# A change to a kernel

A Trainium2 kernel in raw Bass. Each change is traced through the code before it is run; then its result is given, and at the end why.

## The inputs

From the reference program:

~~~python
D_MODEL = 1024
BATCH = 1
SEQ = 256
DEPTH = 2
GRID_W = 64
CTX_LEN = 256
N_HEADS = 16
N_KV_HEADS = 4
HEAD_DIM = 64
GROUP = N_HEADS // N_KV_HEADS
ROPE_THETA = 10000.0
Q_BLOCK = 128
CONV_WIDTH = 3
SC_WIDTH = D_MODEL
DN_HEADS = 8
DN_DIM = 128
DN_CHUNK = 64
D_FF = 2816
N_BRANCH = 3
N_SUB = 3
EPS = 1e-6
ATT_Q = N_HEADS * HEAD_DIM
ATT_KV = N_KV_HEADS * HEAD_DIM
DN_W = DN_HEADS * DN_DIM
BRANCH_W = ATT_Q
SPLIT_SIZES = (ATT_Q, ATT_KV, ATT_KV, SC_WIDTH, SC_WIDTH, SC_WIDTH, 3 * DN_W, DN_W, DN_HEADS, DN_HEADS, DN_HEADS, DN_HEADS, N_BRANCH * D_MODEL)
D_IN_PROJ = ATT_Q + 2 * ATT_KV + 3 * SC_WIDTH + 4 * DN_W + 4 * DN_HEADS + N_BRANCH * D_MODEL
kernel_name = 'hybrid_dit_gqa_shortconv_gdn_macaron'
_drawn_inputs = setup_inputs
def setup_inputs(seed: int = 0) -> dict:
    key = jax.random.key(seed)
    ks = jax.random.split(key, 24)
    f32 = jnp.float32
    D = D_MODEL
    def nrm(k, shape, scale):
        return jax.random.normal(k, shape, f32) * scale
    dt = jnp.exp(jax.random.uniform(ks[17], (DEPTH, 2, DN_HEADS), f32, math.log(1e-3), math.log(1e-1)))
    return {
        'x': nrm(ks[0], (BATCH, SEQ, D), 1.0),
        'c': nrm(ks[1], (BATCH, D), 1.0),
        'ctx': nrm(ks[2], (BATCH, CTX_LEN, D), 1.0),
        'c_ctx': nrm(ks[3], (D,), 1.0),
        'w_ada': nrm(ks[4], (DEPTH, D, 3 * N_SUB * D), 0.5 * D ** -0.5),
        'b_ada': nrm(ks[5], (DEPTH, 3 * N_SUB * D), 0.02),
        'norm_g': 1.0 + nrm(ks[6], (DEPTH, N_SUB, D), 0.05),
        'ffn_w1': nrm(ks[7], (DEPTH, 2, D, D_FF), D ** -0.5),
        'ffn_w3': nrm(ks[8], (DEPTH, 2, D, D_FF), D ** -0.5),
        'ffn_w2': nrm(ks[9], (DEPTH, 2, D_FF, D), D_FF ** -0.5),
        'w_in': nrm(ks[10], (DEPTH, D, D_IN_PROJ), D ** -0.5),
        'b_in': nrm(ks[11], (DEPTH, D_IN_PROJ), 0.02),
        'q_norm_g': 1.0 + nrm(ks[12], (DEPTH, HEAD_DIM), 0.05),
        'k_norm_g': 1.0 + nrm(ks[13], (DEPTH, HEAD_DIM), 0.05),
        'sc_conv': nrm(ks[14], (DEPTH, CONV_WIDTH, SC_WIDTH), CONV_WIDTH ** -0.5),
        'dn_conv': nrm(ks[15], (DEPTH, CONV_WIDTH, 3 * DN_W), CONV_WIDTH ** -0.5),
        'dn_a_log': jnp.log(jax.random.uniform(ks[16], (DEPTH, 2, DN_HEADS), f32, 1.0, 16.0)),
        'dn_dt_bias': dt + jnp.log(-jnp.expm1(-dt)),
        'dn_norm_g': 1.0 + nrm(ks[18], (DEPTH, DN_DIM), 0.05),
        'w_br': nrm(ks[19], (DEPTH, N_BRANCH, BRANCH_W, D), BRANCH_W ** -0.5),
        'w_out': nrm(ks[20], (DEPTH, D, D), D ** -0.5),
        'final_norm_g': 1.0 + nrm(ks[21], (D,), 0.05),
    }
def setup_inputs(seed=0):
    import zlib
    import numpy as np
    out = dict(_drawn_inputs(seed))
    spreads = {}
    factors = {'ctx': 2.742, 'b_in': 4.514, 'q_norm_g': 8.0, 'k_norm_g': 8.0, 'dn_norm_g': 7.252}
    for name, (base, spread) in spreads.items():
        noise = np.random.default_rng([zlib.crc32(name.encode()), seed]).standard_normal(out[name].shape)
        drawn = base * np.exp(spread * noise) if base else spread * noise
        out[name] = __import__('jax').numpy.asarray(drawn.astype(out[name].dtype))
    for name, factor in factors.items():
        out[name] = (out[name] * factor).astype(out[name].dtype)
    return out
~~~

## The kernel

This version passes the check below. Parts that the changes do not touch are left out, as marked.

~~~python
from contextlib import ExitStack, contextmanager
import numpy as np
import concourse.bass as bass
from concourse import mybir
D = 1024
KT = D // 128
SEQ, CTX = 256, 256
T = CTX + SEQ
TC = T // 128
DEPTH = 2
HD = 64
NH, NKV = 16, 4
DNH = 8
DFF = 2816
FT = DFF // 128
EPS = 1e-6
# ... lines 17 to 26 left out
V_HEAD = 14
HV = 13
V_CONV = V_HEAD + DNH * HV
CV = 6
# ... lines 31 to 38 left out
C_ID, C_OFF, C_ONE, C_BLK, C_PERM = 0, 128, 256, 384, 512
C_LV = 640
C_NM = C_LV + 7 * 128
# ... lines 42 to 48 stand in the diff
HBN = 48
ADA_GROUPS = 18
LEADS = 4
def plan():
    at, blk = {}, 0
    def take(key, nblocks):
        nonlocal blk
        at[key] = (blk, blk)
# ... lines 57 to 60 left out
        at[key] = (groups, n)
# ... lines 62 to 86 left out
    for g, b, lead in steps:
# ... lines 88 to 95 left out
def build(nc, stream, h_in, vecs_in, rows_in, wab_in, consts_in, gcd, out):
# ... lines 97 to 99 left out
    P = plan()
    NB = P["blocks"]
    ctx = ExitStack()
    with ctx:
        def sb(name, shape, dt=f32):
            return ctx.enter_context(nc.sbuf_tensor(name, shape, dt))
        def sem(name):
            return ctx.enter_context(nc.semaphore(name))
# ... lines 108 to 111 left out
        uh = sb("uh", [128, KT, T], f32r)
        ul = sb("ul", [128, KT, T], f32r)
# ... lines 114 to 116 left out
        cst = sb("cst", [128, NC])
# ... lines 118 to 127 left out
        tab = sb("tab", [128, DNH, HBN])
# ... lines 129 to 132 left out
        scr_r = sb("scr_r", [128, 3, 2 * 512], f32r)
# ... lines 134 to 138 left out
        bank = [ctx.enter_context(nc.psum_tensor(f"bank{i}", [128, 512], f32)) for i in range(8)]
        wab = m[:, 0:KT * 32]
        m3 = m[:, :].rearrange("p (k t) -> p k t", k=KT)
        ident = cst[:, C_ID:C_ID + 128]
        ones = cst[:, C_ONE:C_ONE + 128]
        def s_(a, n):
            return scr[:, a:a + n]
        nsq = s_(0, 1024).rearrange("p (a t) -> p a t", a=2)
        nvar, nrs = s_(1024, 512), s_(1536, 512)
        nacc = s_(2048, 512)
        nut = m[:, 1024:3072].rearrange("p (a t) -> p a t", a=4)
# ... lines 150 to 156 stand in the diff
        gate = s_(3084, 512)
        ktok = s_(3596, 512)
        vtok = s_(4108, 512)
        Gs = s_(4620, 512)
        KQs = s_(5132, 512)
        St = s_(5644, 512).rearrange("p (b d e) -> p b d e", b=2, d=2)
# ... lines 163 to 165 left out
        hsq = s_(4620, 1024).rearrange("p (d t) -> p d t", d=2)
        hrs = s_(0, 1024).rearrange("p (d t) -> p d t", d=2)
        DT = m[:, 0:1024].rearrange("p (d t) -> p d t", d=2)
        Qt = m[:, 1024:2048].rearrange("p (d t) -> p d t", d=2)
        eo = Qt
        AT = m[:, 2048:3072].rearrange("p (d t) -> p d t", d=2)
        IT = m[:, 3072:4096].rearrange("p (d t) -> p d t", d=2)
# ... lines 173 to 179 stand in the diff
        asq, ars = s_(4096, 512), s_(4608, 512)
        asw, ax = s_(5120, 512), s_(5632, 512)
        axs = (ax, kraw[:, :])
        Pb = s_(4096, 2048).rearrange("p (n a t) -> p n a t", n=2, a=2)
        PT = gcr
        c4 = s_(0, 512)
# ... lines 186 to 189 left out
        raw_in = [sem(f"raw_in{j}") for j in range(4)]
        hi_ready, lo_ready, panel_done = sem("hi_ready"), sem("lo_ready"), sem("panel_done")
        pair_done = [sem("pair_done0"), sem("pair_done1")]
        consts_loaded, vecs_loaded, h_loaded, wab_loaded = (sem(n) for n in (
            "consts_loaded", "vecs_loaded", "h_loaded", "wab_loaded"))
        setup_act, setup_dve = sem("setup_act"), sem("setup_dve")
        ada_in = [sem(f"ada_in{k}") for k in range(8)]
        ada_used = sem("ada_used")
        ada_row, ada_turned, mod_ready = (sem(n) for n in ("ada_row", "ada_turned", "mod_ready"))
        res_ready, norm_gain, aff_ready = sem("res_ready"), sem("norm_gain"), sem("aff_ready")
        sq_added = sem("sq_added")
# ... lines 201 to 207 stand in the diff
            "gct_ready", "gct_turned", "gct_copied", "gcd_stored", "gcr_loaded"))
        E = {n: sem(n) for n in (
            "hv_ready", "hb_ready", "hgc_ready", "pre_ready", "tap_ready", "conv_ready", "silu_ready", "hsq_ready",
            "l2_sum", "l2_var", "l2_rstd", "kn_ready", "qn_ready", "k_turned", "v_turned", "ktok_ready", "vtok_ready",
# ... lines 212 to 216 left out
        dve_step, act_step = sem("dve_step"), sem("act_step")
        A = {n: sem(n) for n in (
            "a_x", "a_sq", "a_sum", "a_var", "a_rstd", "a_norm", "a_swap", "a_done", "a_vx", "a_vturn", "a_vtok",
            "s_sum", "s_max", "s_exp", "s_scaled", "s_turned", "s_pt", "s_pv", "att_hi", "att_low")}
        C = {n: sem(n) for n in ("c_vec", "c_p4", "c_out", "c_hi", "c_ready", "br_gate", "mh_ready", "mx_ready")}
        out_ready, out_stored = sem("out_ready"), sem("out_stored")
# ... lines 223 to 252 left out
        def lead(l, j):
            if j == 1:
                return P[("ada1", l, 0)][0]
            g0, rides = P[("rides", l, j // 2, 0)]
            return g0 if rides else None
# ... lines 258 to 260 left out
        FIRST = ([(t, j) for j0 in (0, 2) for t in range(4) for j in (j0, j0 + 1)],
# ... lines 262 to 360 left out
        def _(act):
            steps = Steps(act, act_step)
            def split(B, j):
                if isinstance(B, int) and B >= NB:
                    return
                act.wait_ge(raw_in[j], 16 * (B + 1))
                if not (isinstance(B, int) and B == 0):
                    act.wait_ge(panel_done, 4 * (B - 1) + j + 1)
                act.activation(whi[:, j, :], raw[:, j, :], ACT.Copy).then_inc(hi_ready, 1)
# ... lines 370 to 382 left out
            def ada_evac(g, row=arow):
                act.wait_ge(ada_used, 4 * g + 4)
                have(act, ada_turned, g)
                act.activation(row, bank[4][:, 0:256], ACT.Copy).then_inc(ada_row, 1)
# ... lines 387 to 431 left out
            def ffn(l, f):
# ... lines 433 to 435 left out
                if f == 1 and l + 1 < DEPTH:
                    act.wait_ge(C["mx_ready"], 8 * (l + 1))
                    act.dma_start(wab, wab_in[:, (l + 1) * KT * 32:(l + 2) * KT * 32]).then_inc(wab_reloaded, 16)
                for p, tiles in enumerate(PIECES):
                    B0, G0 = P[("up", l, f, p)]
                    g0, rides = P[("rides", l, f, p)]
                    act.wait_ge(panel_done, 4 * B0)
                    def step(i, first):
# ... lines 444 to 446 left out
                        for k in range(2):
# ... lines 448 to 450 left out
                            act.wait_ge(panel_done, 4 * B + 2 * k + 1)
# ... lines 452 to 455 left out
                            act.activation(bh[:, ds(2 * i + k, 1), c0:T].rearrange("p a t -> p (a t)"), hbuf[:, k, c0:T],
                                           ACT.Copy).then_inc(hid_hi, 1)
# ... lines 458 to 464 left out
                        last_residual(B0, G0, 3 * l + 1 + 2 * f)
                        continue
# ... lines 467 to 485 stand in the diff
                act.activation(SM[:, 768:832], SM[:, 576:640], ACT.Exp).then_inc(ab_exp, 1)
            def prep_in(l, b, n):
                s0 = 1 if l == DEPTH - 1 else 0
                j = (1, 0, 2)[n]
                a = s0 if j == 0 else 0
                act.wait_ge(E["hv_ready"], l * DNH + b + 1)
                act.wait_ge(panel_done, 4 * (P[("head", l)][0] + b) + (3 if j == 2 else 2))
                act.activation(pre[:, j, a:2, 1:257], bank[j][:, :].rearrange("p (s t) -> p s t", s=2)[:, a:2, :], ACT.Identity,
                               bias=hv[:, j:j + 1]).then_inc(E["pre_ready"], 1)
            def prep_tap(l, b, n):
                s0 = 1 if l == DEPTH - 1 else 0
                j = (1, 0, 2)[n]
                a = s0 if j == 0 else 0
                act.wait_ge(E["pre_ready"], 3 * (l * DNH + b) + n + 1)
                if j == 0:
                    wait(act, E["qt_ready"], 2 * (l * DNH + b))
                x = kraw[:, :] if j == 1 else qkv[:, j, :]
                y = x.rearrange("p (s t) -> p s t", s=2)[:, a:2, :]
                act.activation(y, pre[:, j, a:2, 0:256], ACT.Identity, scale=hv[:, 4 + 3 * j:5 + 3 * j]).then_inc(E["tap_ready"], 1)
# ... lines 505 to 508 left out
            def prep_silu(l, b, n):
                c0 = CTX if l == DEPTH - 1 else 0
                o = l * DNH + b
                j = (1, 0, 2)[n]
                a = c0 if j == 0 else 0
                x = kraw if j == 1 else qkv[:, j, :]
                act.wait_ge(E["conv_ready"], 3 * o + n + 1)
                act.activation(x[:, a:T], x[:, a:T], ACT.Silu).then_inc(E["silu_ready"], 1)
                if j != 2:
                    act.wait_ge(E["silu_ready"], 3 * o + n + 1)
                    wait(act, E["it_ready"], 2 * o)
                    act.activation(hsq[:, n, a:T], x[:, a:T], ACT.Square).then_inc(E["hsq_ready"], 1)
# ... lines 521 to 538 left out
            def output_and_front(l, b, output, front):
                c0 = CTX if l == DEPTH - 1 else 0
                o, f = l * DNH + b - 1, l * DNH + b
                def low_a(d):
                    act.wait_ge(E["at_ready"], 2 * f + d + 1)
                    act.activation(ATr[:, d, :], AT[:, d, :], ACT.Copy).then_inc(E["atr_ready"], 1)
                if output:
                    act.wait_ge(E["o_sum"], o + 1)
                    act.activation(eo[:, 0, c0:T], bank[6][:, c0:T], ACT.Square).then_inc(E["osq_ready"], 1)
                if front:
                    act.wait_ge(E["v_turned"], f + 1)
                    act.activation(vtok, bank[2][:, :], ACT.Copy).then_inc(E["vtok_ready"], 1)
                    act.wait_ge(E["k_turned"], f + 1)
                    act.activation(ktok, bank[5][:, :], ACT.Copy).then_inc(E["ktok_ready"], 1)
                if output:
                    act.wait_ge(E["on_var"], o + 1)
                    rsqrt(eo[:, 1, c0:T], eo[:, 1, c0:T], E["on_rstd"])
                if front:
                    act.wait_ge(E["kq_sum"], f + 1)
                    act.activation(KQs[:, c0:T], bank[3][:, c0:T], ACT.Copy).then_inc(E["kq_ready"], 1)
                    low_a(0)
                    low_a(1)
                if output:
                    act.wait_ge(E["on_ready"], o + 1)
                    act.activation(bh[:, ds(b - 1, 1), c0:T].rearrange("p a t -> p (a t)"), gate[:, c0:T],
                                   ACT.Copy).then_inc(E["bh_ready"], 1)
            def head(l, b, follow):
# ... lines 566 to 608 left out
                    decays(l, b)
                    gate_in(l, b)
# ... lines 611 to 630 stand in the diff
                gate_in(l, 0)
                output_and_front(l, 0, False, True)
                split(B0 + 1, 2)
# ... lines 634 to 638 left out
            def branch(l, r):
# ... lines 640 to 643 left out
                def step(i):
                    B = B0 + i
                    for k in range(2):
# ... lines 647 to 651 left out
                        act.wait_ge(panel_done, 4 * B + 2 * k + 1)
# ... lines 653 to 734 left out
            def conv(l):
                B0, G0 = P[("conv", l)]
                c0 = CTX if l == DEPTH - 1 else 0
                with steps.loop(0, 2, 0) as i:
                    B = B0 + 3 * i
                    n0 = 8 * l + 4 * i
                    for t in range(4):
                        q = 3 * t
                        split(B + q // 4 + 1, q % 4)
                        act.wait_ge(panel_done, 4 * B + q + 1)
# ... lines 745 to 751 left out
                        act.activation(bh[:, ds(4 * i + t, 1), c0:T].rearrange("p a t -> p (a t)"), cz[:, t % 2, c0:T],
                                       ACT.Copy).then_inc(C["c_hi"], 1)
            def project_out(l):
                B0, G0 = P[("out", l)]
                c0 = CTX if l == DEPTH - 1 else 0
                act.wait_ge(panel_done, 4 * B0)
                have(act, pair_done[1], G0)
                for t in range(KT):
                    act.activation(uh[:, t, c0:T], m3[:, t, c0:T], ACT.Copy).then_inc(C["mh_ready"], 1)
# ... lines 761 to 767 left out
            for g in range(2, LEADS):
                ada_evac(g)
            act.wait_ge(ada_turned, 1 + LEADS)
            act.dma_start(wab, wab_in[:, 0:KT * 32]).then_inc(wab_loaded, 16)
            for l in range(DEPTH):
                norm(3 * l, l, 0)
# ... lines 774 to 780 stand in the diff
                attention(l)
                branch(l, 1)
                conv(l)
# ... lines 784 to 790 left out
        def _(dve):
            steps = Steps(dve, dve_step)
            stt = dve.scalar_tensor_tensor
            def split(B, j):
                if isinstance(B, int) and B >= NB:
                    return
                dve.wait_ge(hi_ready, 4 * B + j + 1)
                dve.tensor_tensor(wlo[:, j, :], raw[:, j, :], whi[:, j, :].bitcast(f32), ALU.subtract).then_inc(lo_ready, 1)
            for s in (*pair_done, mod_ready, E["head_ready"], C["c_out"]):
                dve.sem_inc(s, 1)
            dve.memset(cstat[:, :, :], 0.0).then_inc(setup_dve, 1)
            def ada_mod(g, l, local):
                have(dve, ada_turned, g + 1)
                b0 = l * NVL + V_ADA + 4 * local
                bias = vec[:, ds(b0, 4)].rearrange("p (a b) -> p a b", b=1).broadcast_to([128, 4, 2])
                dve.tensor_tensor(mod[:, ds(4 * g, 4), :], bank[5][:, 0:8].rearrange("p (a b) -> p a b", b=2), bias,
                                  ALU.add).then_inc(mod_ready, 1)
            def norm_var(n):
                c0 = norm_conds(n)
                dve.wait_ge(sq_used, 2 * n + 2)
                dve.tensor_scalar(nvar[:, c0:T], bank[6][:, c0:T], 1.0 / D, EPS, ALU.mult, ALU.add).then_inc(var_ready, 1)
# ... lines 812 to 869 left out
            def ffn(l, f):
                c0 = CTX if l == DEPTH - 1 and f == 1 else 0
                tile0 = (2 * l + f) * FT
                for p, tiles in enumerate(PIECES):
# ... lines 874 to 876 left out
                    def step(i, first):
                        B, G, n0 = B0 + i, G0 + i, tile0 + 2 * i
                        for k in range(2):
# ... lines 880 to 883 left out
                            dve.wait_ge(panel_done, 4 * B + 2 * k + 2)
                            dve.tensor_tensor(hbuf[:, k, c0:T], sil[:, k, c0:T], bank[2 * k + 1][:, c0:T],
                                              ALU.mult).then_inc(pair_done[k], 1)
                            split(B + 1, 2 * k + 1)
                            dve.wait_ge(hid_hi, n0 + k + 1)
                            dve.tensor_tensor(bl[:, ds(2 * i + k, 1), c0:T].rearrange("p a t -> p (a t)"), hbuf[:, k, c0:T],
                                              bh[:, ds(2 * i + k, 1), c0:T].rearrange("p a t -> p (a t)").bitcast(f32),
                                              ALU.subtract).then_inc(hid_ready, 1)
# ... lines 892 to 903 left out
                        last_residual(B0, G0, 3 * l + 1 + 2 * f, c0)
                    else:
                        with dve.Fori(0, 2) as i:
# ... lines 907 to 918 stand in the diff
                steps.do(dve.tensor_tensor(q3(960), ps[:, :, 16:32], row(R_AB + 16, 16), ALU.add))
                steps.sync()
# ... lines 921 to 926 stand in the diff
                steps.sync()
# ... lines 928 to 940 stand in the diff
                steps.do(dve.tensor_tensor(q(768), q(768), q(832), ALU.mult))
                steps.sync()
                for kind, src in ((HB_G, 384), (HB_GC, 448), (HB_NEG, 640), (HB_BETA, 832), (HB_KD, 768), (HB_TOT, 704)):
                    for d in range(2):
                        dst = tab[:, :, (kind * 2 + d) * 4:(kind * 2 + d) * 4 + 4]
# ... lines 946 to 955 stand in the diff
                have(dve, pair_done[1], G0 + b)
                for j in range(3):
# ... lines 958 to 961 left out
            def prep_conv(l, b, n):
                c0 = CTX if l == DEPTH - 1 else 0
                s0 = c0 // CTX
                o = l * DNH + b
                j = (1, 0, 2)[n]
                a = s0 if j == 0 else 0
                dve.wait_ge(E["hv_ready"], o + 1)
                dve.wait_ge(E["tap_ready"], 3 * o + n + 1)
                x = kraw[:, :] if j == 1 else qkv[:, j, :]
                y = x.rearrange("p (s t) -> p s t", s=2)[:, a:2, :]
                tap = lambda i: hv[:, 4 + 3 * j + i:5 + 3 * j + i]
# ... lines 973 to 988 stand in the diff
                dve.tensor_tensor(qkv[:, 1, :], kraw[:, :], hrs[:, 0, :], ALU.mult).then_inc(E["kn_ready"], 1)
            def q_norm(l, b):
                c0 = CTX if l == DEPTH - 1 else 0
                o = l * DNH + b
                dve.wait_ge(E["l2_rstd"], 2 * o + 2)
                stt(out=qkv[:, 0, c0:T], in0=qkv[:, 0, c0:T], scalar=128 ** -0.5, in1=hrs[:, 1, c0:T],
# ... lines 995 to 999 left out
                    dve.tensor_copy(hgc[:, :], tab[:, ds(b, 1), 8 * HB_GC:8 * HB_GC + 8].rearrange("p a n -> p (a n)")).then_inc(E["hgc_ready"], 1)
# ... lines 1001 to 1008 left out
            def output_and_front(l, b, output, front):
# ... lines 1010 to 1051 left out
            def head(l, b, follow):
# ... lines 1053 to 1087 left out
                for s in range(TC):
                    for d in range(2):
                        c = chunk(d, s)
                        if s:
                            dve.wait_ge(E["ks_sum"], 6 * o + 2 * (s - 1) + d + 1)
                            stt(out=Rr[:, d, :], in0=bank[4 + d][:, 0:128], scalar=hb[:, hcol(HB_NEG, d, c)],
                                in1=vtok[:, 128 * c:128 * c + 128], op0=ALU.mult, op1=ALU.add).then_inc(E["r_ready"], 1)
# ... lines 1095 to 1106 left out
                    if s < TC - 1:
                        for d in range(2):
# ... lines 1109 to 1112 left out
                            else:
                                dve.wait_ge(E["s_ready"], 6 * o + 2 * (s - 1) + d + 1)
                                stt(out=St[:, s % 2, d, :], in0=St[:, (s - 1) % 2, d, :], scalar=hb[:, hcol(HB_TOT, d, c)],
                                    in1=state_bank(d, follow), op0=ALU.mult, op1=ALU.add).then_inc(E["s_ready"], 1)
                    if s == 1:
                        split(B + 1, 2)
                output_and_front(l, b, True, follow)
# ... lines 1120 to 1132 stand in the diff
                split(B0 + 1, 2)
                with steps.loop(1, DNH - 1, HSTEPS) as b:
                    head(l, b, True)
# ... lines 1136 to 1138 left out
            def branch(l, r):
# ... lines 1140 to 1143 left out
                def step(i):
                    B = B0 + i
                    for k in range(2):
# ... lines 1147 to 1154 left out
                        dve.wait_ge(panel_done, 4 * B + 2 * k + 2)
                        dve.wait_ge(C["br_gate"], n0 + 2 * i + k + 1)
                        mt = m3[:, ds(2 * i + k, 1), c0:T].rearrange("p a t -> p (a t)")
                        if r == 0:
                            dve.tensor_tensor(mt, sil[:, k, c0:T], bank[2 * k + 1][:, c0:T], ALU.mult).then_inc(pair_done[k], 1)
# ... lines 1160 to 1229 left out
            def conv(l):
# ... lines 1231 to 1237 left out
                with steps.loop(0, 2, 4 * 4 - 2) as i:
# ... lines 1239 to 1242 left out
                    for t in range(4):
# ... lines 1244 to 1271 left out
                        dve.wait_ge(panel_done, 4 * B + q + 3)
                        z = cz[:, t % 2, :]
                        stt(out=z[:, c0:T], in0=bank[(q + 2) % 4][:, c0:T], scalar=v(2), in1=cy[:, c0:T],
                            op0=ALU.add, op1=ALU.mult).then_inc(C["c_out"], 1)
# ... lines 1276 to 1278 left out
                        if t == 1:
                            ins.then_inc(pair_done[0], 1)
                        elif t == 3:
                            ins.then_inc(pair_done[1], 1)
                        else:
                            steps.do(ins)
            def project_out(l):
                B0, G0 = P[("out", l)]
                c0 = CTX if l == DEPTH - 1 else 0
                for t in range(KT):
                    dve.wait_ge(C["mh_ready"], 8 * l + t + 1)
                    dve.tensor_tensor(ul[:, t, c0:T], m3[:, t, c0:T], uh[:, t, c0:T].bitcast(f32), ALU.subtract).then_inc(C["mx_ready"], 1)
# ... lines 1291 to 1294 left out
            for g in range(2):
                ada_mod(g, 0, g)
            norm_var(0)
            for g in range(2, LEADS):
                ada_mod(g, 0, g)
            for l in range(DEPTH):
# ... lines 1301 to 1307 stand in the diff
                branch(l, 1)
                conv(l)
                branch(l, 2)
# ... lines 1311 to 1315 left out
        def _(pe):
            mm = pe.matmul
            def panel(B, j, xh, xl, c0, kts=KT, ready=None, lo=0, hi=None):
                hi = 3 * kts if hi is None else hi
                if lo == 0:
                    pe.wait_ge(lo_ready, 4 * B + j + 1)
                w = lambda t, a: a[:, j, 128 * t:128 * t + 128]
                for n in range(lo, hi):
                    t, r = n // 3, n % 3
                    if ready is not None and r == 0:
                        pe.wait_ge(ready[0], ready[1] + t + 1)
                    a, x = ((whi, xh), (whi, xl), (wlo, xh))[r]
                    last = mm(bank[j][:, c0:T], w(t, a), x[:, t, c0:T], start=n == 0, stop=n == 3 * kts - 1)
                if hi == 3 * kts:
                    last.then_inc(panel_done, 1)
            def pair_free(G, j):
                if j % 2 == 0:
                    have(pe, pair_done[j // 2], G)
            def ada_pair(g, k):
                for s in range(2):
# ... lines 1336 to 1344 left out
                    for kk in range(2):
                        for half in range(2):
                            at = 32 * (2 * kk + half)
# ... lines 1348 to 1350 left out
            def ada_turn(g, row=arow):
                have(pe, ada_row, g + 1)
                have(pe, mod_ready, g)
                for t in range(2):
                    last = mm(bank[5][:, 4 * t:4 * t + 4], row[:, 128 * t:128 * t + 128], cst[:, C_SEL:C_SEL + 4], start=True, stop=True)
                last.then_inc(ada_turned, 1)
# ... lines 1357 to 1389 left out
            def first_panels(B, G, c0s, n, order):
                for t, j in order:
                    if t == 0:
                        pair_free(G, j)
                    panel(B, j, uh, ul, c0s[j], ready=(u_ready, 8 * n) if j == 0 else None, lo=3 * t, hi=3 * t + 3)
            def ffn(l, f, n):
                c0 = CTX if l == DEPTH - 1 and f == 1 else 0
                tile0 = (2 * l + f) * FT
                for p, tiles in enumerate(PIECES):
                    B0, G0 = P[("up", l, f, p)]
                    g0, rides = P[("rides", l, f, p)]
                    def step(i, first):
                        B, G = B0 + i, G0 + i
# ... lines 1403 to 1423 left out
                    first_down(B0, G0, c0, tiles, tile0)
                    for i in range(2):
                        for j in range(0 if i else 2, 4):
# ... lines 1427 to 1440 stand in the diff
                g = SM[:, 384:448].rearrange("p (c n) -> p c n", c=TC)
                for c in range(TC):
                    for d in range(2):
                        mm(bank[7][:, 128 + 16 * c + 8 * d:136 + 16 * c + 8 * d], cst[:, C_CUM + 128 * d:C_CUM + 128 * d + 128],
# ... lines 1445 to 1447 left out
            def projections(l, b, issued, follow):
                B0, G0 = P[("head", l)]
                c0 = CTX if l == DEPTH - 1 else 0
                B, G = B0 + b, G0 + b
                at_ = [issued]
                def project(n):
                    n = n if follow else min(n, 96 - at_[0])
                    while n:
                        k_, at = at_[0] // 24, at_[0] % 24
                        k = min(n, 24 - at)
                        j, nxt = k_ % 4, k_ // 4
                        if at == 0:
                            pair_free(G + nxt, j)
                        all_tokens = j in (1, 2) or (not follow if nxt == 0 else isinstance(b, int) and b == DNH - 1)
                        panel(B + nxt, j, uh, ul, 0 if all_tokens else c0, lo=at, hi=at + k)
                        at_[0] += k
                        n -= k
                return project
            def output_and_front(l, b, output, front, project):
# ... lines 1467 to 1471 left out
                if front:
                    pe.wait_ge(E["silu_ready"], 3 * f + 3)
                    for c in range(TC):
                        last = pe.transpose(bank[2][:, sl(c)], qkv[:, 2, sl(c)], ident)
                    last.then_inc(E["v_turned"], 1)
                if output:
                    pe.wait_ge(E["osq_ready"], o + 1)
# ... lines 1479 to 1485 stand in the diff
                last.then_inc(E["gram"], 1)
                for c in range(TC):
                    last = pe.transpose(bank[5][:, sl(c)], qkv[:, 1, sl(c)], ident)
                last.then_inc(E["k_turned"], 1)
                project(fill[0])
# ... lines 1491 to 1508 left out
            def head(l, b, follow):
                c0 = CTX if l == DEPTH - 1 else 0
                project = projections(l, b, 48, follow)
# ... lines 1512 to 1531 left out
                for v in range(7):
                    fill = 3
# ... lines 1534 to 1560 left out
                for s in range(TC):
# ... lines 1562 to 1567 left out
                    for d in range(2):
# ... lines 1569 to 1575 left out
                        mm(bank[4 + d][:, 128:256], XTf[:, d, sl(c)], r, start=True, stop=True).then_inc(E["y_sum"], 1)
                    project(2)
                    for d in range(2):
                        c = chunk(d, s)
                        if s < TC - 1:
# ... lines 1581 to 1583 left out
                            mm(state_bank(d, follow), ktok[:, sl(c)], vd[:, d, :], start=True, stop=True).then_inc(E["ds_sum"], 1)
                    for d in range(2):
# ... lines 1586 to 1595 left out
                        last = mm(bank[6][:, sl(c)], vn[:, d, :], IT[:, d, sl(c)], start=first[0],
                                  stop=False, skip_group_check=True)
                        first[0] = False
                    project(1)
# ... lines 1600 to 1627 stand in the diff
                head(l, DNH, False)
            def branch(l, r, ready):
                B0, G0 = P[("br", l, r)]
# ... lines 1631 to 1669 left out
            def attention(l):
# ... lines 1671 to 1674 left out
                for j in range(10):
                    B, at = B0 + j // 4, j % 4
# ... lines 1677 to 1713 left out
                def pv(n):
# ... lines 1715 to 1719 left out
                    for b in ((kind,) if kind else (0, 1)):
                        for kt in range(4 if kind else 2):
                            for a in range(2):
                                at = 128 * (kt if kind else 2 * b + kt)
# ... lines 1724 to 1767 left out
def _tables():
# ... lines 1769 to 1787 left out
    ang = np.concatenate([(t // GW).astype(np.float32)[:, None] * inv, (t % GW).astype(np.float32)[:, None] * inv], 1)
    cos, sin = np.cos(ang).T, np.sin(ang).T
    c[:, C_COS:C_COS + 256] = np.tile(cos, (4, 1))
    c[:, C_SIN:C_SIN + 256] = np.tile(np.concatenate([-sin, sin]), (2, 1))
    for kk in range(2):
# ... lines 1793 to 1798 stand in the diff
    return np.concatenate([np.arange(64 * x, 64 * x + 64) for x in heads])
def _panels(w):
    k, mm = w.shape
    p = w.reshape(k // 128, 128, mm // 128, 128).transpose(2, 1, 0, 3)
# ... lines 1803 to 1805 left out
def _stream(w_ada, ffn_w1, ffn_w3, ffn_w2, w_in, w_br, w_out):
    P = plan()
# ... lines 1808 to 1815 left out
    for g in range(DEPTH * ADA_GROUPS):
        at = 4 * (P["blocks"] + g)
        s[at:at + 4] = ada(g)
    qo = _q_order()
    for l in range(DEPTH):
        wi = w_in[l]
        for f in range(2):
            at = 0
# ... lines 1824 to 1850 left out
def _vectors(c, c_ctx, b_ada, norm_g, b_in, q_norm_g, k_norm_g, sc_conv, dn_conv, dn_norm_g, final_norm_g):
    v = np.zeros((128, NV), np.float32)
    for l in range(DEPTH):
# ... lines 1854 to 1860 left out
        for n in range(DNH):
            at = V_HEAD + HV * n
# ... lines 1863 to 1866 left out
        for n in range(KT):
            at = V_CONV + CV * n
# ... lines 1869 to 1907 left out
~~~

## The check

Each version is built for the chip and then run in the instruction-level simulator with its race detector on. The run must end, and the outputs must be finite and agree with the reference within bounds. A version can fail by a data race, a semaphore race, a deadlock, NaN or inf, wrong values, a read of memory that it has not written, or a refusal by the build. The simulator fills memory that was never written with NaN and refuses most reads of bytes that still belong to an earlier tile.

## Change 1, to the kernel above

~~~diff
--- before.py
+++ after.py
@@ -42,7 +42,8 @@
 C_CUM = C_NM + 256
 C_COS, C_SIN = C_CUM + 256, C_CUM + 512
 C_SEL = C_CUM + 768
-NC = C_SEL + 4
+C_S4 = C_SEL + 4
+NC = C_S4 + 32
 R_AB, R_DT, R_AL = 0, 32, 48
 NR = 64
 HB_G, HB_GC, HB_NEG, HB_BETA, HB_KD, HB_TOT = range(6)
@@ -150,7 +151,8 @@
         sil = s_(3072, 1024).rearrange("p (a t) -> p a t", a=2)
         hbuf = s_(4096, 1024).rearrange("p (a t) -> p a t", a=2)
         arow, arow_mixer = s_(5120, 256), m[:, 3072:3328]
-        SM = s_(5120, 1024)
+        SM = m[:, 2048:3072]
+        abT = m[:, 1536:2048]
         ada_slots = [adaw[:, 0, :], adaw[:, 1, :], *(m[:, 1024 * k:1024 * k + 1024] for k in range(4)), s_(2560, 1024), s_(3584, 1024)]
         pre = s_(0, 3 * 516).rearrange("p (j s t) -> p j s t", j=3, s=2)
         qkv = s_(1548, 1536).rearrange("p (j t) -> p j t", j=3)
@@ -173,7 +175,6 @@
         eg = gcr
         ATr, XT, Pm = (scr_r[:, k, :].rearrange("p (d t) -> p d t", d=2) for k in range(3))
         X = ATr
-        wabh, wabl = scr_r[:, 0, 0:256], scr_r[:, 0, 256:512]
         kT = s_(0, 1024).rearrange("p (a t) -> p a t", a=2)
         vt = s_(1024, 1024).rearrange("p (a c f) -> p a c f", a=2, c=TC)
         qx = s_(2048, 2048).rearrange("p (a t) -> p a t", a=4)
@@ -201,7 +202,7 @@
         sq_ready, sq_used, var_ready, rstd_ready, ut_ready, uh_ready, u_ready = (sem(n) for n in (
             "sq_ready", "sq_used", "var_ready", "rstd_ready", "ut_ready", "uh_ready", "u_ready"))
         sil_ready, hid_hi, hid_ready = sem("sil_ready"), sem("hid_hi"), sem("hid_ready")
-        wab_reloaded, wab_hi, wab_lo = sem("wab_reloaded"), sem("wab_hi"), sem("wab_lo")
+        wab_reloaded, ab_acc, ab_flat = sem("wab_reloaded"), sem("ab_acc"), sem("ab_flat")
         ab_sum, ab_z, ab_exp, g_ready, gc_sum, gc_exp, tab_ready = (sem(n) for n in (
             "ab_sum", "ab_z", "ab_exp", "g_ready", "gc_sum", "gc_exp", "tab_ready"))
         gct_ready, gct_turned, gct_copied, gcd_stored, gcr_loaded = (sem(n) for n in (
@@ -467,19 +468,17 @@
                     with act.Fori(0, 2) as i:
                         for j in range(4):
                             split(B0 + i + 1, j)
-            def ab(l):
-                if l:
-                    act.wait_ge(wab_reloaded, 16 * l)
-                else:
-                    act.wait_ge(wab_loaded, 32)
-                act.activation(wabh, wab, ACT.Copy).then_inc(wab_hi, 1)
-                ada_evac(lead(l, 1), arow_mixer)
+            def ab_rows(l):
+                act.wait_ge(ab_acc, l + 1)
+                act.activation(abT, bank[6][:, :], ACT.Copy).then_inc(ab_flat, 1)
+            def ab_rates(l):
                 act.wait_ge(ab_z, 2 * l + 1)
                 act.activation(SM[:, 128:192], SM[:, 64:128], ACT.Exp)
                 act.activation(SM[:, 192:256], SM[:, 960:1024], ACT.Exp, scale=-1.0)
                 steps.do(act.activation(SM[:, 256:272], rows[:, l, R_AL:R_AL + 16], ACT.Exp))
                 steps.sync()
                 act.activation(SM[:, 320:384], SM[:, 128:192], ACT.Ln, bias=1.0).then_inc(ab_exp, 1)
+            def ab_decays(l):
                 act.wait_ge(ab_z, 2 * l + 2)
                 act.activation(SM[:, 640:704], SM[:, 448:512], ACT.Exp)
                 act.activation(SM[:, 704:768], SM[:, 512:576], ACT.Exp)
@@ -611,20 +610,29 @@
                 output_and_front(l, b, True, follow)
             def heads(l):
                 B0 = P[("head", l)][0]
-                act.wait_ge(panel_done, 4 * B0)
+                ada_evac(lead(l, 1), arow_mixer)
+                ab_rows(l)
+                prep_in(l, 0, 0)
+                prep_tap(l, 0, 0)
+                prep_in(l, 0, 1)
+                act.wait_ge(E["pre_ready"], 3 * l * DNH + 2)
+                act.sem_inc(pair_done[0], 1)
+                ab_rates(l)
+                prep_tap(l, 0, 1)
+                split(B0 + 1, 0)
+                prep_in(l, 0, 2)
+                prep_tap(l, 0, 2)
+                split(B0 + 1, 1)
+                ab_decays(l)
+                prep_silu(l, 0, 0)
                 act.wait_ge(gct_copied, l + 1)
                 act.dma_start(gcd[l * DNH:(l + 1) * DNH, :].rearrange("h (r t) -> (h r) t", t=128), SM[0:64, 0:128]).then_inc(gcd_stored, 16)
-                act.wait_ge(tab_ready, l + 1)
-                for n in range(3):
-                    prep_in(l, 0, n)
-                    prep_tap(l, 0, n)
+                prep_silu(l, 0, 1)
+                prep_silu(l, 0, 2)
                 act.wait_ge(gcd_stored, 16 * (l + 1))
                 load_rows(l, 0)
-                for n in range(3):
-                    prep_silu(l, 0, n)
-                split(B0 + 1, 0)
-                split(B0 + 1, 1)
                 log_exp()
+                act.wait_ge(tab_ready, l + 1)
                 for n in range(2):
                     prep_rsqrt(l, 0, n)
                 decays(l, 0)
@@ -774,7 +782,6 @@
                 ffn(l, 0)
                 norm_rstd(3 * l + 1)
                 norm(3 * l + 1, l, 1)
-                ab(l)
                 heads(l)
                 attention_kv(l)
                 branch(l, 0)
@@ -907,12 +914,10 @@
                             residual(B0 + i, G0 + i, 4 * i, c0)
                     have(dve, pair_done[0], G0 + 2)
                     have(dve, pair_done[1], G0 + 2)
-            def ab(l):
-                q = lambda a: SM[:, a:a + 64]
-                q3 = lambda a: q(a).rearrange("p (c n) -> p c n", c=TC)
+            q = lambda a: SM[:, a:a + 64]
+            q3 = lambda a: q(a).rearrange("p (c n) -> p c n", c=TC)
+            def ab_logits(l):
                 row = lambda a, n: rows[:, l, a:a + n].rearrange("p (c n) -> p c n", c=1).broadcast_to([128, TC, n])
-                dve.wait_ge(wab_hi, l + 1)
-                dve.tensor_tensor(wabl, wab, wabh.bitcast(f32), ALU.subtract).then_inc(wab_lo, 1)
                 dve.wait_ge(ab_sum, l + 1)
                 ps = bank[7][:, 0:128].rearrange("p (c n) -> p c n", c=TC)
                 dve.tensor_tensor(q3(0), ps[:, :, 0:16], row(R_AB, 16), ALU.add)
@@ -921,6 +926,7 @@
                 steps.do(dve.tensor_tensor(q3(0), q3(0), row(R_DT, 16), ALU.add))
                 steps.sync()
                 stt(out=q(64), in0=q(0), scalar=-1.0, in1=q(0), op0=ALU.mult, op1=ALU.min).then_inc(ab_z, 1)
+            def ab_gates(l):
                 dve.wait_ge(ab_exp, 2 * l + 1)
                 steps.do(stt(out=q(384), in0=q(0), scalar=0.0, in1=q(320), op0=ALU.max, op1=ALU.add))
                 steps.do(dve.tensor_scalar(q(832), q(192), 1.0, None, ALU.add))
@@ -928,13 +934,18 @@
                 al = SM[:, 256:272].rearrange("p (c n) -> p c n", c=1).broadcast_to([128, TC, 16])
                 stt(out=q3(384), in0=q3(384), scalar=-1.0, in1=al, op0=ALU.mult, op1=ALU.mult).then_inc(g_ready, 1)
                 steps.do(dve.reciprocal(q(832), q(832)))
+            def ab_totals(l):
                 dve.wait_ge(gc_sum, l + 1)
                 dve.tensor_copy(q(448), bank[7][:, 128:192])
                 steps.do(dve.tensor_copy(q(512), bank[7][:, 192:256]))
                 steps.sync()
-                dve.tensor_tensor(q(576), q(512), q(448), ALU.subtract).then_inc(ab_z, 1)
                 dve.tensor_copy(q(896).rearrange("p (h d c) -> p h d c", h=DNH, d=2),
                                 q(448).rearrange("p (c d h) -> p h d c", c=TC, d=2)).then_inc(gct_ready, 1)
+                dve.tensor_tensor(q(576), q(512), q(448), ALU.subtract).then_inc(ab_z, 1)
+            def ab_rows(l):
+                dve.wait_ge(gct_turned, l + 1)
+                dve.tensor_copy(SM[0:64, 0:128], bank[7][0:64, 256:384]).then_inc(gct_copied, 1)
+            def ab_table(l):
                 dve.wait_ge(ab_exp, 2 * l + 2)
                 dve.wait_ge(ab_z, 2 * l + 2)
                 steps.do(dve.tensor_scalar(q(640), q(640), -1.0, None, ALU.mult))
@@ -946,10 +957,6 @@
                         s = q(src).rearrange("p (c d h) -> p h d c", c=TC, d=2)[:, :, d, :]
                         last = dve.tensor_copy(dst, s)
                 last.then_inc(tab_ready, 1)
-                dve.wait_ge(gct_turned, l + 1)
-                dve.tensor_copy(SM[0:64, 0:128], bank[7][0:64, 256:384]).then_inc(gct_copied, 1)
-                g = lead(l, 1)
-                ada_mod(g, l, g - ADA_GROUPS * l)
             def prep_vec(l, b):
                 G0 = P[("head", l)][1]
                 v0 = V_HEAD + l * NVL + HV * b
@@ -973,16 +980,17 @@
                 steps.do(stt(out=y, in0=pre[:, j, a:2, 1:257], scalar=tap(1), in1=y, op0=ALU.mult, op1=ALU.add))
                 steps.sync()
                 stt(out=y, in0=pre[:, j, a:2, 2:258], scalar=tap(2), in1=y, op0=ALU.mult, op1=ALU.add).then_inc(E["conv_ready"], 1)
-            def prep_var(l, b):
+            def prep_var(l, b, at=0):
                 c0 = CTX if l == DEPTH - 1 else 0
                 o = l * DNH + b
                 dve.wait_ge(E["conv_ready"], 3 * o + 3)
                 for n in range(2):
                     a = c0 if n else 0
                     dve.wait_ge(E["l2_sum"], 2 * o + n + 1)
-                    dve.tensor_scalar(hrs[:, n, a:T], bank[n][:, a:T], EPS, None, ALU.add).then_inc(E["l2_var"], 1)
-                dve.wait_ge(E["l2_var"], 2 * o + 2)
-                dve.sem_inc(pair_done[0], 1)
+                    dve.tensor_scalar(hrs[:, n, a:T], bank[at + n][:, a:T], EPS, None, ALU.add).then_inc(E["l2_var"], 1)
+                if at == 0:
+                    dve.wait_ge(E["l2_var"], 2 * o + 2)
+                    dve.sem_inc(pair_done[0], 1)
             def k_norm(l, b):
                 o = l * DNH + b
                 dve.wait_ge(E["l2_rstd"], 2 * o + 1)
@@ -1120,13 +1128,20 @@
             HSTEPS = 6 + 3
             def heads(l):
                 B0 = P[("head", l)][0]
-                dve.wait_ge(panel_done, 4 * B0)
                 prep_vec(l, 0)
-                for n in range(3):
-                    prep_conv(l, 0, n)
+                ab_logits(l)
+                g = lead(l, 1)
+                ada_mod(g, l, g - ADA_GROUPS * l)
+                prep_conv(l, 0, 0)
+                ab_gates(l)
+                prep_conv(l, 0, 1)
                 split(B0 + 1, 0)
+                ab_totals(l)
+                prep_conv(l, 0, 2)
+                ab_rows(l)
                 split(B0 + 1, 1)
-                prep_var(l, 0)
+                ab_table(l)
+                prep_var(l, 0, 4)
                 for d in range(2):
                     decay(l, 0, d)
                 output_and_front(l, 0, False, True)
@@ -1301,7 +1316,6 @@
                 norm(3 * l, l, 0)
                 ffn(l, 0)
                 norm(3 * l + 1, l, 1)
-                ab(l)
                 heads(l)
                 branch(l, 0)
                 attention(l)
@@ -1427,14 +1441,23 @@
                             pair_free(G0 + i, j)
                             panel(B0 + i, j, bh, bl, c0, kts=tiles)
                     tile0 += tiles
-            def ab_products(l):
-                pe.wait_ge(wab_lo, l + 1)
+            def ab_products(l, t0, t1):
+                if t0 == 0:
+                    if l:
+                        pe.wait_ge(wab_reloaded, 16 * l)
+                    else:
+                        pe.wait_ge(wab_loaded, 32)
+                for t in range(t0, t1):
+                    for r, x in enumerate((uh, ul)):
+                        at = 32 * (2 * (t % 2) + r)
+                        last = mm(bank[6][at:at + 32, :], wab[:, 32 * t:32 * t + 32], x[:, t, :].bitcast(f32),
+                                  start=t < 2, stop=t >= KT - 2)
+                if t1 == KT:
+                    last.then_inc(ab_acc, 1)
+            def ab_turn(l):
+                pe.wait_ge(ab_flat, l + 1)
                 for c in range(TC):
-                    s = slice(128 * c, 128 * c + 128)
-                    for t in range(KT):
-                        for r, (x, w) in enumerate(((uh, wabh), (ul, wabh), (uh, wabl))):
-                            last = mm(bank[7][:, 32 * c:32 * c + 32], x[:, t, s], w[:, 32 * t:32 * t + 32],
-                                      start=t == 0 and r == 0, stop=t == KT - 1 and r == 2)
+                    last = mm(bank[7][:, 32 * c:32 * c + 32], abT[:, 128 * c:128 * c + 128], cst[:, C_S4:C_S4 + 32], start=True, stop=True)
                 last.then_inc(ab_sum, 1)
             def ab_sums(l):
                 pe.wait_ge(g_ready, l + 1)
@@ -1479,7 +1502,7 @@
                     mm(bank[7][:, c0:T], ones, eo[:, 0, c0:T], start=True, stop=True).then_inc(E["on_sum"], 1)
                 if not front:
                     return
-                fill = (4, 10, 8) if output else (8, 16, 12)
+                fill = (4, 10, 8) if output else (8, 10, 6)
                 pe.wait_ge(E["kn_ready"], f + 1)
                 for c in range(TC):
                     last = mm(bank[4][:, sl(c)], qkv[:, 1, sl(c)], qkv[:, 1, sl(c)], start=True, stop=True)
@@ -1600,28 +1623,38 @@
                 last.then_inc(E["o_sum"], 1)
                 project(3)
                 output_and_front(l, b, True, follow, project)
-            def square_sum(l, b, n):
+            def square_sum(l, b, n, at=0):
                 a = (CTX if l == DEPTH - 1 else 0) if n else 0
                 pe.wait_ge(E["hsq_ready"], 2 * (l * DNH + b) + n + 1)
-                mm(bank[n][:, a:T], ones, hsq[:, n, a:T], start=True, stop=True).then_inc(E["l2_sum"], 1)
+                mm(bank[at + n][:, a:T], ones, hsq[:, n, a:T], start=True, stop=True).then_inc(E["l2_sum"], 1)
             def heads(l, n):
                 B0, G0 = P[("head", l)]
                 c0 = CTX if l == DEPTH - 1 else 0
                 g = lead(l, 1)
                 c0s = (c0, 0, 0, c0)
-                first_panels(B0, G0, c0s, n, FIRST[0])
-                first_panels(B0, G0, c0s, n, FIRST[1])
-                ab_products(l)
-                first_panels(B0, G0, c0s, n, FIRST[2])
+                done = 0
+                for t in range(KT):
+                    first_panels(B0, G0, c0s, n, [(t, 0), (t, 1)])
+                    if t in (3, 5, 7):
+                        ab_products(l, done, t + 1)
+                        done = t + 1
+                pair_free(G0, 2)
+                panel(B0, 2, uh, ul, c0s[2], hi=6)
+                ab_turn(l)
+                ada_turn(g, arow_mixer)
+                panel(B0, 2, uh, ul, c0s[2], lo=6)
                 ab_sums(l)
-                first_panels(B0, G0, c0s, n, FIRST[3])
+                panel(B0, 3, uh, ul, c0s[3], hi=12)
                 pe.wait_ge(gct_ready, l + 1)
                 pe.transpose(bank[7][0:64, 256:384], SM[:, 896:960], ident).then_inc(gct_turned, 1)
-                ada_turn(g, arow_mixer)
+                panel(B0, 3, uh, ul, c0s[3], lo=12)
                 have(pe, mod_ready, g + 1)
-                for n in range(2):
-                    square_sum(l, 0, n)
-                output_and_front(l, 0, False, True, projections(l, 0, 96, True))
+                project = projections(l, 0, 96, True)
+                project(12)
+                square_sum(l, 0, 0, 4)
+                project(6)
+                square_sum(l, 0, 1, 4)
+                output_and_front(l, 0, False, True, project)
                 with pe.Fori(1, DNH - 1) as b:
                     head(l, b, True)
                 head(l, DNH - 1, True)
@@ -1793,6 +1826,7 @@
         for half in range(2):
             for k in range(2):
                 c[32 * (2 * kk + half) + k, C_SEL + 2 * half + k] = 1
+    c[:, C_S4:C_S4 + 32] = (i[:, None] % 32) == np.arange(32)[None, :]
     return c
 def _q_order():
     heads = [(2 * p + a) * 4 + i for p in range(2) for i in range(4) for a in range(2)]
~~~

### Trace

1. Hunks in order.
 - Constants: `C_S4` adds 32 columns to `cst`.
 - Views: `SM` moves from scratch 5120:6144 to `m[:, 2048:3072]`; `abT` is `m[:, 1536:2048]`; `wabh`/`wabl` go.
 - Semaphores: `wab_hi`, `wab_lo` become `ab_acc`, `ab_flat`.
 - ACT: `ab` is cut into `ab_rows`, `ab_rates`, `ab_decays`, woven into `heads`; ACT increments `pair_done[0]`.
 - DVE: `ab` is cut into logits, gates, totals, rows, table; `ab_z` moves behind the `gct_ready` copy; `prep_var` gets `at`.
 - PE: `ab_products` uses bank 6 strips, `ab_turn` bank 7; `fill` shrinks to (8, 10, 6); `square_sum` gets `at`; `heads` is reordered.
 - `_tables` fills `C_S4`.

2. Do the new products compute the same sum? `at = 32 * (2 * (t % 2) + r)` gives strips 0 and 32 for t=0, 64 and 96 for t=1, 0 and 32 again for t=2, and 64 and 96 for t=7. `start=t < 2` opens each strip once, and `stop=t >= KT - 2` closes each once. The Trainium skill (PSUM) says `first_mm` clears the bank only on the quadrants written, so one strip's start leaves the other three alone. Output width 512 fp32 is one bank. `wab` is fp32 and the bitcast of `uh`/`ul` is fp32, so both operands have one dtype. `abT` slice [128,128] against `C_S4` [128,32] adds the partitions p, p+32, p+64, p+96: hi and lo, even and odd t. This equals u·w. The value of `i` in `_tables` is set in left-out lines.

3. Is bank 6 free at t=3? `norm_var` reads it and increments `var_ready`; rstd, `nut`, `uh`, `ul` and `u_ready` descend from that. `ready=(u_ready, 8 * n)` is waited in panel 0 for each t before the products of that t. ACT reads bank 6 only after `ab_acc`, which the last of 16 products carries. The bank is quiet by then.

4. Do `SM` and `abT` land on live bytes? `nut` is `m[:, 1024:3072]`: `abT` is its slot 1 and `SM` slots 2 and 3. ACT writes `abT` after `ab_acc`, behind u_ready for all eight t. DVE writes `q3(0)` after `ab_sum`, behind `ab_flat`. `wab` at 0:256 is not touched by `nut`; DT at 0:1024 is written by DVE after `ab_logits` has waited for `ab_sum`, so PE's reads of `wab` are over. For l=1 the reload starts after `mx_ready` 8, which closes the reads of `m3`, and PE waits `wab_reloaded` 16. For l=0 PE now takes the `wab_loaded` 32 wait that ACT had; `rows` reaches DVE and ACT through ab_acc, ab_flat, ab_sum, ab_z.

5. `SM` also overlaps AT. The store reads `SM[0:64, 0:128]`; ACT waits `gcd_stored` before `load_rows` and `prep_rsqrt`. `l2_rstd` leads to `kn_ready` and to the Gram product, hence before AT. PE's transpose read of 896:960 ends with `gct_turned`, which DVE waits for. ACT's reads of `SM` end with the second `ab_exp`, waited in `ab_table`. The row copy over columns 0:128 follows `ab_gates`, whose `ab_exp` wait ends ACT's read of 64:128.

6. Bank 7: logits read 0:128 and reach PE through `ab_z`, `ab_exp`, `g_ready` before `ab_sums`. Totals read 128:256 before `gct_ready`, then the transpose follows. `mod_ready` no longer implies that the 256:384 copy has finished, since `ada_mod` moved ahead of it. Does PE write bank 7 early? The next printed writes go to bank 0 and to 4 and 5, then bank 2; the rest of the front stands behind `kn_ready`, which DVE issues after `ab_rows`.

7. Banks 4 and 5 for `square_sum`: bank 4 is read by `ada_evac`, and `ada_turn` waits `ada_row`. Bank 5 is read by `ada_mod`, and PE holds `have(pe, mod_ready, g + 1)` first. Afterwards the Gram matrix overwrites bank 4 and the k transposes bank 5, both behind `kn_ready`. `k_norm` follows both variance reads on DVE, and the Trainium skill calls this queue strict FIFO (PSUM) with a pipe flush before the next op starts (VectorE). Both reads precede the overwrite.

8. `pair_done[0]`: ACT waits `pre_ready` 3·8·l+2, so banks 1 and 0 are both evacuated, then increments. `at=4` suppresses DVE's increment for head 0, leaving one per head. DVE's next one, for head 1, depends on head 1's panels, which waited for ACT's. The two sources are ordered and the count is right.

9. Counts of `project`: head 0 starts at 96 and head 1 assumes 48, so 48 matmuls are due. Printed now: 12+6 before the front. `fill` fell from (8,16,12) to (8,10,6). If the left-out calls use the third entry twice, old 8+16+24=48 and new 18+8+10+12=48. The 18 added equals the 18 removed under that use; the call sites are not all visible.

10. Deadlock walk, l=0. ACT evacuates ada, waits `ab_acc`, gives `ab_flat`. PE has panels 0 and 1 done, six matmuls of panel 2, then `ab_turn`, `ada_turn`. DVE: `hv_ready`, logits, `ada_mod`, conv 0 (tap 1 came before `ab_rates`), gates, conv 1, split 0, totals. PE `ab_sums` needs `g_ready`; ACT `prep_in` 2 needs panel 2, which PE finishes before `ab_sums`. ACT `ab_decays` needs `ab_z` 2, from totals. DVE conv 2 needs tap 3, issued before `ab_decays`. `ab_rows` needs `gct_turned`, halfway through panel 3. ACT's `gct_copied` wait follows with conv 1 already satisfied. `project(12)` needs lo_ready of the next block and ACT's increment, both earlier. No cycle appears; l=1 and the middle heads use the same order or the defaults.

11. Scratch: `prep_vec` now runs straight after norm, without `panel_done` 4*B0. If its left-out lines touch `pre` edges (0:1548), the old users are nsq, nvar and nrs. Their PE and ACT reads end before `var_ready` and `rstd_ready`, which precede DVE's norm results. `hrs` over `pre` waits conv_ready 3o+3. `hsq` at 4620:5644 no longer meets `SM`.

12. `tab`: the old ACT wait on `tab_ready` preceded the taps, so `prep_conv` carried it back to DVE. Now DVE goes from `ab_table` through `prep_var` to `decay`. The Trainium skill (VectorE) warns that same-engine read-after-write needs a semaphore. Does the copy of `tab` into `hgc` wait? The lines just before it are left out, so this remains open and cannot carry a verdict.

13. In `ab_totals` the copy into 896 and the subtraction both follow `steps.sync()`, so swapping them is harmless. ACT's `SM[:, 448:640]` is complete at `ab_z`.

14. Weighing: no printed line fails. The riskiest printed access is `square_sum` into banks 4 and 5, closed by `have(pe, mod_ready, g + 1)` and `ada_row`. The remaining doubt is the `tab` read-back of step 12, which would be a data race if unguarded. The forecast is a pass.

Verdict before the run: it passes the check (chance of passing: 70 in 100).

### Result

The version failed with a data race.

~~~text
RaceCondition: Single-core race (core 0)
READ(tab) without proper synchronization with prior op WRITE(tab) which is DVE instruction #251, but this READ is only synchronized with DVE instructions through #248.
Prior Instruction I-6592 : DVE TensorCopy out=[dt.float32@tab_set+8:[[384, 128], [48, 8], [1, 4]]] in=[dt.float32@m_set+2496:[[4096, 128], [1, 8], [16, 4]]] 
Current Instruction I-6607 : DVE TensorCopy out=[dt.float32@hgc_set:[[8, 128], [1, 8]]] in=[dt.float32@tab_set+8:[[384, 128], [1, 8]]]  update:S[hgc_ready]++1
~~~

## Trying a fix

Step 12 left this open. DVE instruction #251, I-6592, writes `tab` at offset 8, the `HB_GC` columns; I-6607 copies them into `hgc`, synchronised only through #248. DVE needs its own `tab_ready` wait before `decay`; the later ACT wait gives it none.

~~~diff
--- before.py
+++ after.py
@@ -1143,4 +1143,5 @@
                 ab_table(l)
                 prep_var(l, 0, 4)
+                dve.wait_ge(tab_ready, l + 1)
                 for d in range(2):
                     decay(l, 0, d)
~~~

The last copy of `ab_table` increments `tab_ready` once per layer, so a wait for `l + 1` orders all twelve copies before the first read in `decay`. The increment stands earlier in the same queue, so the wait adds no cycle, and ACT may wait on the same count. What remains is a second fault behind the first, in the left-out front or in the `project` calls; the printed orders show none. Chance of passing: 80 in 100.

The patched version passed the check.

The run confirms that the report is gone and that the check finds no second fault behind it; the patched version was not run on a chip. The patch cures the fault and gives up no part of the change. It tested one place only, after `prep_var(l, 0, 4)`. That the first read stands in `decay` is a guess: the header above the printed `hgc` copy is left out.

## Why change 1 failed

The rule, from the skill's VectorE page and the message: DVE program order does not make a same-engine read-after-write safe. Beside the route through ACT, the old `prep_var` protected these lines by waiting for `conv_ready` and `l2_var`, which DVE incremented after the copies.

On a chip, nine more copies and two `prep_var` operations lie between; the page measured that one intervening DVE operation removes the stale read. So the checker alone probably objects; not run.

The trace in hindsight. Step 12 had part of the mechanism and left the question open; step 14 then forecast a pass, in effect assuming some unseen wait. The printed code spoke against that: no printed DVE line of the failing version waits for `tab_ready`, and `prep_var(l, 0, 4)` waits for nothing that follows the copies. Removed waits with no printed replacement should have outweighed an imagined one. Step 8 noted that `at=4` suppresses the increment but missed that it also drops the `l2_var` wait, so "no printed line fails" in step 14 was unsupported.

Step 7 is also loose: it rests on a "pipe flush before the next op starts", whereas the VectorE page says the DRAIN is no data-visibility fence and that an operation not held starts earlier. No fault there is reported, and the patched version, which keeps those lines, passes the check. The recount in step 9 (48 and 48) holds under its stated assumption.

To carry over. When a change moves or drops waits, or moves a write behind them, check that some wait that covers the write, or an explicit drain, still stands between an engine's write and its own later read of it. On VectorE, program order alone does not replace it.
